# A change to a kernel

A Trainium2 kernel in Tile. Each change is traced through the code before it is run; then its result is given, and at the end why.

## The inputs

From the reference program:

~~~python
D_MODEL = 1024
BATCH = 1
SEQ = 2048
DEPTH = 1
CHUNK = 64
N_META = 16
N_MIXERS = 4
NORM_EPS = 1e-6
S5_GROUP = 16
S5_GROUPS = D_MODEL // S5_GROUP
S5_STATE = 64
S5_DT_MIN = 1e-3
S5_DT_MAX = 1e-1
RG_WIDTH = (4 * D_MODEL // 3) // 64 * 64
RG_BLOCKS = 16
RG_BLOCK = RG_WIDTH // RG_BLOCKS
RG_CONV = 4
RG_C = 8.0
SB_HEADS = 16
SB_HEAD_DIM = D_MODEL // SB_HEADS
SB_QBLOCK = 128
HG_HEADS = 8
HG_HEAD_DIM = D_MODEL // HG_HEADS
HG_BLOCK = math.gcd(CHUNK, N_META)
D_FF = (8 * D_MODEL // 3 + 127) // 128 * 128
FFN_CONV = 3
kernel_name = 'hybrid_streaming_encoder'
_first_inputs = setup_inputs
_narrow_inputs = setup_inputs
~~~

The reference program's inputs, by name, type and shape:

~~~text
x: float32 [1, 2048, 1024]
meta_tokens: float32 [16, 1024]
norm_mix: float32 [1, 1024]
norm_ffn: float32 [1, 1024]
s5_w_in: float32 [1, 1024, 1024]
s5_lam_re: float32 [1, 64, 64]
s5_lam_im: float32 [1, 64, 64]
s5_log_dt: float32 [1, 64]
s5_b_re: float32 [1, 64, 64, 16]
s5_b_im: float32 [1, 64, 64, 16]
s5_c_re: float32 [1, 64, 16, 64]
s5_c_im: float32 [1, 64, 16, 64]
s5_d: float32 [1, 1024]
s5_w_glu: float32 [1, 1024, 2048]
rg_w_in: float32 [0, 1024, 2688]
rg_conv_w: float32 [0, 4, 1344]
rg_conv_b: float32 [0, 1344]
rg_w_a: float32 [0, 16, 84, 84]
rg_b_a: float32 [0, 1344]
rg_w_i: float32 [0, 16, 84, 84]
rg_b_i: float32 [0, 1344]
rg_lambda: float32 [0, 1344]
rg_w_out: float32 [0, 1344, 1024]
sb_w_qkv: float32 [0, 1024, 3072]
sb_q_norm: float32 [0, 64]
sb_k_norm: float32 [0, 64]
sb_w_out: float32 [0, 1024, 1024]
hg_w_in: float32 [0, 1024, 4096]
hg_gamma: float32 [1, 1024]
hg_o_norm: float32 [0, 1024]
hg_w_out: float32 [0, 1024, 1024]
ffn_w_up: float32 [1, 1024, 5632]
ffn_conv_w: float32 [1, 3, 5632]
ffn_conv_b: float32 [1, 5632]
ffn_w_down: float32 [1, 2816, 1024]
~~~

## The kernel

This version passes the check below. Parts that the changes do not touch are left out, as marked.

~~~python
import itertools
import math
from contextlib import ExitStack
import concourse.bass as bass
import concourse.tile as tile
from concourse import mybir
from concourse.masks import make_identity
from concourse._compat import with_exitstack
F16 = mybir.dt.float16
F32 = mybir.dt.float32
AF = mybir.ActivationFunctionType
ALU = mybir.AluOpType
P = 128
D = 1024
DK = 8
T = 16
NCB = 8
G = 8
FF = 2816
NF = 22
EPS = 1e-6
WS = 16.0
YS = 0.25
GS = 64.0
AS = 1.0 / 16.0
def _split(v, bits):
    m, e = math.frexp(v)
    return math.ldexp(math.floor(m * 2.0 ** bits), e - bits)
TWO_PI = 2.0 * math.pi
# ... lines 30 to 32 left out
RND = 1.5 * 2.0 ** 23
PI_IN = 3.1415925
@with_exitstack
def tile_kernel(ctx: ExitStack, tc: tile.TileContext, x, meta, norm_mix, norm_ffn, w_in, lam_re, lam_im, log_dt,
                b_re, b_im, c_re, c_im, d_skip, w_glu, w_up, conv_w, conv_b, w_down, out):
    nc = tc.nc
    V, A, PE, PO, SY = nc.vector, nc.scalar, nc.tensor, nc.gpsimd, nc.sync
    x3 = x[0].rearrange("(k t) d -> t k d", t=T)
    o3 = out[0].rearrange("(k t) d -> t k d", t=T)
    const = ctx.enter_context(tc.tile_pool(name="const", bufs=1))
    dram = ctx.enter_context(tc.tile_pool(name="dram", bufs=1, space=bass.MemoryType.DRAM))
    ident = const.tile([P, P], F32, name="ident")
    make_identity(nc, ident)
    mhalf = const.tile([P, 1], F32, name="mhalf")
    V.memset(mhalf, -0.5)
    gains = const.tile([P, 16], F32, name="gains")
    cwt = const.tile([P, 4, 44], F32, name="cwt")
    yd = dram.tile([T, P, D], F32, name="yd")
    ymd = dram.tile([P, 2, NCB], F32, name="ymd")
    h1d = dram.tile([T, P, D], F32, name="h1d")
    hd = [dram.tile([8, 64, 28 * P], F16, name=f"hd{i}") for i in range(2)]
    def rstd_of(pool, ss, n, nm):
        ms = pool.tile([P, 1], F32, tag="ms", bufs=4, name=f"ms{nm}")
        PO.tensor_scalar(ms[:n], ss[:n], 1.0 / D, EPS, op0=ALU.mult, op1=ALU.add)
        r = pool.tile([P, 1], F32, tag="rs", bufs=4, name=f"rs{nm}")
        PO.tensor_tensor(r[:n], ms[:n], mhalf[:n], op=ALU.pow)
        return r
    def mm3(ps, sh, sl, mh, ml, first, last):
        PE.matmul(out=ps, lhsT=sh, rhs=mh, start=first, stop=False)
        PE.matmul(out=ps, lhsT=sh, rhs=ml, start=False, stop=False)
        PE.matmul(out=ps, lhsT=sl, rhs=mh, start=False, stop=last)
    ctx.enter_context(tc.manual_schedule())
    psum = ctx.enter_context(tc.tile_pool(name="psum", bufs=2, space=bass.MemoryType.PSUM))
    cl = ctx.enter_context(ExitStack())
    big = cl.enter_context(tc.tile_pool(name="big", bufs=1))
    gl = cl.enter_context(tc.tile_pool(name="gl", bufs=1))
    wg, yT, gps, wg_eng = [], {}, {}, [PO]
    def alloc_wg():
        wg.extend(big.tile([P, DK, 2 * D], F16, tag=f"big{i}", name=f"wg{i}") for i in range(2))
    def split_wg(i, pool, tag, bufs):
        dk, hh = divmod(i, 2)
        cs_ = slice(D * hh, D * hh + D)
        st = pool.tile([P, D], F32, tag=tag, bufs=bufs, name=f"gst{dk}_{hh}")
        PO.dma_start(out=st, in_=w_glu[0, dk * P:(dk + 1) * P, cs_])
# ... lines 77 to 85 left out
    def tile_of_step(n):
        return n // 2 + 8 * (n % 2)
    def load_y(t, tile_of, d0=0, d1=DK):
        yts[t] = tile_of("yt", [P, D], F32, f"yt{t}_{d0}")
        SY.dma_start(out=yts[t][:, 0:P * (d1 - d0)], in_=yd[tile_of_step(t), :, P * d0:P * d1])
    def prep_y(t, tile_of, d0=0, d1=DK, eng=A):
        w = P * (d1 - d0)
        if t not in yT:
            yT[t] = gl.tile([P, 2, DK, P], F16, tag="yT", bufs=2, name=f"yT_{t}")
# ... lines 95 to 103 left out
    def glu_mm(t, d0=0, d1=DK):
        if t not in gps:
            tags = ("u", "u", "v", "v") if t % 2 == 0 else ("t", "t", "y", "y")
            gps[t] = [psum.tile([P, 512], F32, tag=tags[i], name=f"g{t}_{i}") for i in range(4)]
        for dk in range(d0, d1):
            for (a, b) in ((0, 0), (0, 1), (1, 0)):
                for o in range(4):
                    PE.matmul(out=gps[t][o], lhsT=yT[t][:, a, dk], rhs=wg[b][:, dk, 512 * o:512 * o + 512],
                              start=(dk == 0 and a + b == 0), stop=(dk == DK - 1 and a == 1))
    with ExitStack() as c2:
        ld = c2.enter_context(tc.tile_pool(name="ld", bufs=2, side="right"))
        s5 = c2.enter_context(tc.tile_pool(name="s5", bufs=1, side="right"))
        hnT = [big.tile([P, DK, T, P], F16, tag=f"big{i}", name=f"hnT{i}") for i in range(2)]
        hmT = [big.tile([P, DK, T], F16, name=f"hmT{i}") for i in range(2)]
        hl = s5.tile([P, 2, 2, D], F16, tag="yf", name="hl")
        junk = s5.tile([P, D], F32, tag="Toep", name="junk")
        xslots = {}
        def load_x(r, eng):
            if r == T:
                xt = s5.tile([P, D], F32, tag="tmp", name="xm")
            elif r < 3 or r >= 13:
                tag, bufs = (("S", 2), ("S", 2), ("Z", 1))[r if r < 3 else r - 13]
                xt = s5.tile([P, D], F32, tag=tag, bufs=bufs, name=f"xt{r}")
            else:
                if r % 2:
                    tag, bufs = (("Win", 1), ("CA", 2), ("CA", 2), ("U", 2), ("U", 2))[(r - 3) // 2]
                    xslots[r // 2] = s5.tile([P, 2, D], F32, tag=tag, bufs=bufs, name=f"xs{r}")
# ... lines 131 to 134 left out
        def norm_a(r, xt):
            n = P if r < T else T
            ss = ld.tile([P, 1], F32, tag="ss", bufs=4, name=f"ss{r}")
            A.activation(junk[:n], xt[:n], AF.Square, accum_out=ss[:n])
            return rstd_of(ld, ss, n, f"a{r}")
        def norm_b(r, xt, rs):
            n = P if r < T else T
            hi, lo = hl[:n, r % 2, 0], hl[:n, r % 2, 1]
            A.activation(hi, xt[:n], AF.Copy, scale=rs[:n])
            V.scalar_tensor_tensor(lo, xt[:n], rs[:n], hi, op0=ALU.mult, op1=ALU.subtract)
            for t, s in zip(hnT if r < T else hmT, (hi, lo)):
                SY.dma_start_transpose(out=t[:, :, r, :] if r < T else t, in_=s)
        NG = NCB * G
        pre = s5.tile([P, NG, T + 1], F32, name="pre")
        pim = s5.tile([P, NG, T + 1], F32, name="pim")
        coef = s5.tile([P, 4, NG], F32, name="coef")
        asc = s5.tile([P, 7, 2, 32], F32, name="asc")
        sgn = s5.tile([P, 1], F32, name="sgn")
        eye = s5.tile([P, T], F32, name="eye")
        ddg = s5.tile([P, NCB, T], F32, name="ddg")
        def setup_load():
            gst = ld.tile([16, P], F32, tag="gst", bufs=1, name="gst")
            SY.dma_start(out=gst[0:8], in_=norm_mix[0].rearrange("(a p) -> a p", p=P))
            SY.dma_start(out=gst[8:16], in_=norm_ffn[0].rearrange("(a p) -> a p", p=P))
            return gst
        def setup(gst):
            tg = psum.tile([P, 512], F32, tag="t", name="tg")
            PE.transpose(out=tg[:, 0:16], in_=gst, identity=ident[:16, :16])
            V.tensor_scalar(gains[:, 0:8], tg[:, 0:8], WS, None, op0=ALU.mult)
            V.tensor_copy(gains[:, 8:16], tg[:, 8:16])
        def zero_kd():
            zero = ld.tile([P, 7 * T], F32, tag="zero", bufs=1, name="zero")
            V.memset(zero, 0.0)
            for i in range(2):
                SY.dma_start(out=kd[i].rearrange("h g x -> (h g) x")[:, 0:7 * T], in_=zero)
        def params():
            V.memset(sgn[0:64], 1.0)
            V.memset(sgn[64:128], -1.0)
            lst = ld.tile([64, 2, 2, 64], F32, tag="lst", bufs=1, name="lst")
# ... lines 174 to 176 left out
            ldt = ld.tile([64, 1], F32, tag="ldt", bufs=1, name="ldt")
            A.dma_start(out=ldt, in_=log_dt.rearrange("a g -> g a"))
            def tmp(nm):
                t = ld.tile([P, NG], F32, tag=f"q_{nm}", bufs=1, name=f"q_{nm}")
                return t
            ee, mag, n, s, hs, co, abm = (tmp(v) for v in ("ee", "mag", "n", "s", "hs", "co", "abm"))
            V.memset(ee, math.e)
            dt = ld.tile([64, 1], F32, tag="dt", bufs=1, name="dt")
# ... lines 185 to 187 left out
            zst = ld.tile([64, 2, 2, 64], F32, tag="zst", bufs=1, name="zst")
            V.tensor_scalar(zst, lst, dt, None, op0=ALU.mult)
            yield
            lam = ld.tile([P, 4, NG], F32, tag="lam", bufs=1, name="lam")
            tl = psum.tile([P, 4, NG], F32, tag="t", name="tl")
# ... lines 193 to 198 left out
            dcol = ld.tile([P, NCB], F32, tag="dcol", bufs=1, name="dcol")
# ... lines 200 to 245 left out
            while m < T:
# ... lines 247 to 250 left out
                w = [s5.tile([P, 2, NG, 8], F32, tag="wit", bufs=2, name=f"pw{m}_{i}") for i in range(2)]
# ... lines 252 to 260 left out
            ta = psum.tile([P, 512], F32, tag="t", name="ta")
# ... lines 262 to 267 left out
            for l in range(6):
                r0, i0 = asc[:, l, 0], asc[:, l, 1]
                t3 = ld.tile([P, 32], F32, tag="t3", bufs=1, name=f"t3_{l}")
                t4 = ld.tile([P, 32], F32, tag="t4", bufs=1, name=f"t4_{l}")
# ... lines 272 to 277 left out
        kd = [dram.tile([T, G, 23 * T], F32, name=f"kd{i}") for i in range(2)]
        ud = [dram.tile([T, P, P + 1], F32, name=f"ud{i}") for i in range(3)]
        wv = w_in[0].rearrange("(dk p) n -> p dk n", p=P)
        wt, U = {}, {}
        def load_win(cb):
            if 0 < cb < 3:
                st = s5.tile([P, DK, P], F32, tag="wit", bufs=2, name=f"wst{cb}")
            else:
                st = ld.tile([P, DK, P], F32, tag="wst", bufs=1, name=f"wst{cb}")
            SY.dma_start(out=st, in_=wv[:, :, cb * P:(cb + 1) * P])
            return st
        def split_win(cb, st):
            wp = ld.tile([P, 2, DK, 16, 8], F16, tag="win", bufs=3, name=f"win{cb}")
            ws = [wp[:, i] for i in range(2)]
            for dk in range(DK):
                src = st[:, dk].rearrange("p (g h) -> p h g", h=16)
                A.activation(ws[0][:, dk], src, AF.Copy, scale=gains[:, dk:dk + 1])
                V.scalar_tensor_tensor(ws[1][:, dk], src, gains[:, dk:dk + 1], ws[0][:, dk], op0=ALU.mult,
                                       op1=ALU.subtract)
                yield
            wt[cb] = [t.rearrange("p dk h g -> p dk (h g)") for t in ws]
        um = {}
        ump = {}
        def emit_u_meta(cbs):
            ps = psum.tile([P, len(cbs), T], F32, tag="t", name=f"um{cbs[0]}")
            for i, cb in enumerate(cbs):
                wh, wl = wt[cb]
                for dk in range(DK):
                    mm3(ps[:, i], wh[:, dk], wl[:, dk], hmT[0][:, dk], hmT[1][:, dk], dk == 0, dk == DK - 1)
                ump[cb] = ps[:, i]
        def evict_u_meta(cb):
            um[cb] = s5.tile([P, T], F32, tag="um", bufs=3, name=f"ums{cb}")
            A.activation(um[cb], ump.pop(cb)[:, ::-1], AF.Copy, scale=1.0 / WS)
# ... lines 311 to 313 left out
        def emit_u(cb, q, part=None, w=1, tag=0, dks=range(DK)):
            wh, wl = wt[cb]
            if (cb, q) not in ups:
                ups[cb, q] = psum.tile([P, 4, P], F32, tag=utags[tag], name=f"u{cb}_{q}")
            ps = ups[cb, q]
            r = slice(0, 4) if part is None else slice(part, part + w)
            rr = slice(4 * q + r.start, 4 * q + r.stop)
            for dk in dks:
                mm3(ps[:, r], wh[:, dk], wl[:, dk], hnT[0][:, dk, rr], hnT[1][:, dk, rr], dk == 0, dk == DK - 1)
        def evict_u(cb, q):
            if cb not in um:
                if cb not in ump:
                    emit_u_meta([cb])
                evict_u_meta(cb)
            tag = "us" if cb > 2 or len(done) > 11 else ("us", "us", "sta", "stb")[len(done) % 4]
            us = s5.tile([P, 4, P + 1], F32, tag=tag, bufs=2 if tag == "us" else 1, name=f"us{cb}_{q}")
            PO.tensor_copy(us[:, :, 0:1], um[cb][:, 4 * q:4 * q + 4].unsqueeze(2))
            A.activation(us[:, :, 1:P + 1], ups.pop((cb, q)), AF.Copy, scale=1.0 / WS)
            SY.dma_start(out=ud[cb % 3][4 * q:4 * q + 4].rearrange("r c k -> c r k"), in_=us)
            done.add((cb, q))
        def load_u(cb):
            U[cb] = s5.tile([P, 2, G, P + 1], F32, tag="U", bufs=2, name=f"U{cb}")
            for f in range(2):
                SY.dma_start(out=U[cb][:, f], in_=ud[cb % 3][8 * f:8 * f + 8].rearrange(
                    "r (h g) k -> (r h) g k", g=G))
        Win, CA, Toep, Bb, Z, S, WI, CS, KS = {}, {}, {}, {}, {}, {}, {}, {}, {}
        def load_bc(cb, eng=PO):
            gs = slice(G * cb, G * cb + G)
            xs = []
            for i in range(2):
                t = s5.tile([P, G, T], F32, tag=f"X{i}", name=f"X{i}_{cb}")
                for c, b in enumerate((b_re, b_im) if i == 0 else (b_im, b_re)):
                    eng.dma_start(out=t[64 * c:64 * c + 64], in_=b[0, gs].rearrange("g p h -> p g h"))
                xs.append(t)
            ct = s5.tile([P, 3, 64], F32, tag="ct", name=f"ct{cb}")
            for i, cc in enumerate((c_re, c_im, c_re)):
                eng.dma_start(out=ct[:, i], in_=cc[0, gs].rearrange("g h p -> (g h) p"))
            return xs, ct
        def gen_b(cb, xs):
            gs = slice(G * cb, G * cb + G)
            cf = [coef[:, i, gs].unsqueeze(2).to_broadcast([P, G, T]) for i in range(4)]
            bb = s5.tile([P, G + 1, T], F32, tag="bb", bufs=2, name=f"bb{cb}")
            bs = s5.tile([P, G, T], F32, tag="bs", name=f"bs{cb}")
            t1 = s5.tile([P, G, T], F32, tag="bt1", name=f"bt1_{cb}")
            t2 = s5.tile([P, G, T], F32, tag="bt2", name=f"bt2_{cb}")
# ... lines 359 to 372 left out
            for f in range(2):
                wit = s5.tile([P, G, 8, T], F32, tag="wit", bufs=2, name=f"wit{cb}_{f}")
                tm = s5.tile([P, G, 8, T], F32, tag="tmp", name=f"wtm{cb}_{f}")
# ... lines 376 to 385 left out
        def transp(cb):
            win = s5.tile([P, 2, G, P], F32, tag="Win", name=f"Win{cb}")
            for f in range(2):
                for gq in range(2):
                    pt = psum.tile([P, 4, P], F32, tag="t", name=f"wt{cb}_{f}_{gq}")
                    for i in range(4):
                        PE.transpose(out=pt[:, i], in_=WI[cb][f][:, 4 * gq + i].rearrange("p a b -> p (a b)"),
                                     identity=ident)
                    A.copy(win[:, f, 4 * gq:4 * gq + 4], pt)
            Win[cb] = win
        def transp_c(cb, ct):
            pc = psum.tile([P, 2, P], F32, tag="t", name=f"pc{cb}")
            for i in range(2):
                PE.transpose(out=pc[:, i], in_=ct[:, i:i + 2].rearrange("p a b -> p (a b)"), identity=ident)
            cs = s5.tile([P, 2, G, T], F32, tag="cs", name=f"cs{cb}")
            A.activation(cs[:, 0].rearrange("p a b -> p (a b)"), pc[:, 0], AF.Copy, scale=sgn)
            A.activation(cs[:, 1].rearrange("p a b -> p (a b)"), pc[:, 1], AF.Copy, scale=-1.0)
            CS[cb] = cs
        def gen_c(cb):
            cs = CS[cb]
            ca = s5.tile([P, G, T + 1, T], F32, tag="CA", bufs=2, name=f"CA{cb}")
            sh = [P, 4, T + 1, T]
            for gh in range(2):
                g4 = slice(4 * gh, 4 * gh + 4)
                gg = slice(G * cb + 4 * gh, G * cb + 4 * gh + 4)
                tm = s5.tile([P, 4, T + 1, T], F32, tag="tmp", name=f"ctm{cb}_{gh}")
# ... lines 412 to 420 left out
        def emit_k(cb):
            ca = CA[cb]
            kp = psum.tile([P, 2, 256], F32, tag="t", name=f"kp{cb}")
# ... lines 424 to 434 left out
            ks = s5.tile([P, 2, 256], F32, tag="ks", name=f"ks{cb}")
# ... lines 436 to 440 left out
        def load_toep(cb):
            k_ = kd[cb % 2]
            tp = s5.tile([P, G, 256], F32, tag="Toep", name=f"Toep{cb}")
            for r in range(8):
                SY.dma_start(out=tp[16 * r:16 * r + 16], in_=k_[:, :, 16 * r:16 * r + 256])
            Toep[cb] = tp
        def emit_v(cb, tag="v"):
            s = s5.tile([P, 4, 2, P], F32, tag="S", bufs=2, name=f"S{cb}")
            for q2 in range(2):
                vp = psum.tile([P, 2, 2, P], F32, tag=tag, name=f"vp{cb}_{q2}")
# ... lines 451 to 461 left out
        def cstep(cb, l, dst, src, n, nm):
# ... lines 463 to 465 left out
            ta = s5.tile([P, 4, 2, 64], F32, tag="sta", name=f"sta{nm}")
            tb = s5.tile([P, 4, 2, 64], F32, tag="stb", name=f"stb{nm}")
# ... lines 468 to 489 left out
        def emit_z(cb):
            z = s5.tile([P, G, P], F32, tag="Z", name=f"Z{cb}")
            for c in range(2):
                for e in range(2):
                    SY.dma_start(out=z.rearrange("p (q e) k -> p e q k", e=2)[64 * c:64 * c + 64, e],
                                 in_=S[cb][64 * e:64 * e + 64, :, c])
            Z[cb] = z
        def emit_y(cb, mid=None):
            u, tp, ca, z = U[cb], Toep[cb], CA[cb], Z[cb]
            mp = psum.tile([P, 2], F32, tag="y", name=f"mp{cb}")
# ... lines 500 to 506 left out
            mf = s5.tile([P, 2], F32, tag="mf", name=f"mf{cb}")
            A.activation(mf, mp, AF.Gelu_apprx_tanh)
            A.dma_start(out=ymd[:, :, cb], in_=mf)
            yf = s5.tile([P, T, G, T], F32, tag="yf", name=f"yf{cb}")
            for gp in range(4):
                yp = psum.tile([P, 2, 256], F32, tag="y", name=f"yp{cb}_{gp}")
# ... lines 513 to 524 left out
        def drive(*gens):
            gens = list(gens)
            while gens:
                for g in list(gens):
                    if next(g, 0) == 0:
                        gens.remove(g)
        cst = s5.tile([44, 4, P], F32, tag="ks", name="cst")
        def load_cst():
            for i in range(4):
                src = conv_w[0, i] if i < 3 else conv_b[0]
                SY.dma_start(out=cst[:, i], in_=src.rearrange("(a p) -> a p", p=P))
# ... lines 536 to 604 left out
        tcv = psum.tile([P, 4, 44], F32, tag="t", name="tcv")
# ... lines 606 to 611 left out
        NY = (5, 7)
        def s5_tile(kind, shape, dt, nm):
            if kind == "yt" and nm == "yt0_0":
                return ld.tile(shape, dt, tag="wst", bufs=1, name=nm)
            tag, bufs = ("us", 2) if kind == "yh" else ("U", 2) if nm[2] == "1" else ("S", 2)
            return s5.tile(shape, dt, tag=tag, bufs=bufs, name=nm)
        def wg_load(i):
            wgs.append(split_wg(i, ld, "win", 3))
            next(wgs[i])
        def wg_split(i0, i1, eng=PO):
            for i in range(i0, i1):
                wg_eng[0] = eng
                next(wgs[i], 0)
                if i + 3 < 16:
                    wg_load(i + 3)
# ... lines 627 to 630 left out
            def uq(i, dks=range(DK)):
                if i < len(take):
                    emit_u(*take[i], dks=dks)
                    if DK - 1 in dks:
                        evict_u(*take[i])
# ... lines 636 to 687 left out
    hc2 = ctx.enter_context(tc.tile_pool(name="hc2", bufs=1, side="right"))
    hc = [hc2.tile([P, 28, 8, 64], F16, name=f"hc{i}") for i in range(2)]
    m2T = hc2.tile([P, DK, 4], F16, name="m2T")
    fw = ctx.enter_context(tc.tile_pool(name="fw", bufs=1, side="right"))
    NP = NF // 2
    units, loads, users = [], [], {}
    for kb_ in range(2):
        ms_ = range(2 * NP)
        seq_ = [(0, 1), (0, 2), (1, 1), (1, 2), (0, 4), (0, 7), (0, 5), (0, 6), (0, 3)] if kb_ == 0 else []
        for m in ms_:
            seq_ += [(m, i) for i in (1, 2, 6, 7, 4, 5, 3) if (m, i) not in seq_]
        units += [("u", kb_, m, i) for m, i in seq_]
        units += [("d", 2 * kb_ + r, f, n2) for r in range(2) for f in range(NF) for n2 in range(2)]
    for k, x_, m, i in units:
        need = [("d", x_, m)] if k == "d" else [("u", x_, m, 0)] + [("u", x_, m, 1)] * (i not in (1, 2))
        for l in need:
            users[l] = (k, x_, m, i)
            if l not in loads:
                loads.append(l)
    wst, wc, wtmp, ring, w_los, tdone = {}, {}, {}, {}, [], set()
    pos = {"load": 0, "unit": 0}
    uindex = {u: i for i, u in enumerate(units)}
    NR = 9
    NA = 4
    NW = 4
    def w_load():
        if pos["load"] < len(loads):
            l = loads[pos["load"]]
            t = wst[l] = fw.tile([P, D], F32, tag="wst", bufs=NW, name=f"fst{pos['load']}")
            if l[0] == "u":
                m, ab = divmod(l[2], 2)
                c = 2 * m + NF * ab + l[3]
                SY.dma_start(out=t.rearrange("p (dk n) -> p dk n", n=P),
                             in_=w_up[0].rearrange("(dk p) n -> p dk n", p=P)[:, :, c * P:(c + 1) * P])
            else:
                SY.dma_start(out=t, in_=w_down[0, l[2] * P:(l[2] + 1) * P])
            pos["load"] += 1
    def w_chain(x_, m):
        if (x_, m) not in tdone:
            tdone.add((x_, m))
            w_flush()
            s0, s1 = wst["u", x_, m, 0], wst["u", x_, m, 1]
            lo_, hi_ = slice(0, 512), slice(512, 1024)
            tm = wtmp[x_, m] = fw.tile([P, 512], F32, tag="wtmp", bufs=1, name=f"wtmp{x_}_{m}")
            PO.tensor_tensor(tm, s1[:, lo_], s0[:, lo_], op=ALU.subtract)
            PO.tensor_tensor(s1[:, lo_], s1[:, hi_], s1[:, lo_], op=ALU.subtract)
            PO.tensor_tensor(s0[:, lo_], s1[:, lo_], s0[:, lo_], op=ALU.add)
            PO.tensor_tensor(s0[:, hi_], s0[:, hi_], s0[:, lo_], op=ALU.subtract)
    def w_unit():
        n = pos["unit"]
        if n >= len(units):
            return
        pos["unit"] += 1
        k, x_, m, i = units[n]
        if k == "u":
            st = [wst[l] for l in (("u", x_, m, 0), ("u", x_, m, 1)) if l in wst]
            lo_, hi_ = slice(0, 512), slice(512, 1024)
            if i not in (1, 2):
                w_chain(x_, m)
            src = {1: (0, lo_), 2: (0, hi_), 6: (0, lo_), 7: (1, lo_), 4: (0, hi_), 3: (1, hi_)}.get(i)
            src = wtmp.pop((x_, m)) if i == 5 else st[src[0]][:, src[1]]
        else:
            src = wst["d", x_, m][:, 512 * i:512 * i + 512]
        sl_ = n % NR
        w = wc[units[n]] = (fw if sl_ < NA else ring[0]).tile([P, 2, 512], F16, tag=f"wc{sl_}", bufs=1, name=f"wc{n}")
        A.activation(w[:, 0], src, AF.Copy, scale=GS)
        w_los.append((w, src, units[n]))
    def w_flush():
        while w_los:
            w, src, u = w_los.pop(0)
            V.scalar_tensor_tensor(w[:, 1], src, GS, w[:, 0], op0=ALU.mult, op1=ALU.subtract)
            for l in [l for l in wst if users[l] == u]:
                del wst[l]
                w_load()
    def w_units(upto):
        w_flush()
        while pos["unit"] <= upto:
            if pos["unit"] >= len(units):
                return
            w_unit()
    with ExitStack() as c3:
        gp = c3.enter_context(tc.tile_pool(name="gp", bufs=2, side="right"))
        x2 = {}
        def load_x2(t):
            if t < T:
                x2[t] = gp.tile([P, D], F32, tag="x2", name=f"x2_{t}")
                PO.dma_start(out=x2[t], in_=x3[tile_of_step(t)])
        hns = {}
        def split2(dst, src):
            A.copy(dst[:, 0], src)
            V.tensor_tensor(dst[:, 1], src, dst[:, 0], op=ALU.subtract)
        def glu_post(t):
            pt, h1 = gps.pop(t), x2.pop(t)
            j, odd = divmod(t, 2)
            sg = gp.tile([P, D], F32, tag="sg", bufs=1, name=f"sg{t}")
            ss = gp.tile([P, 1], F32, tag="ss", name=f"ss2_{t}")
# ... lines 784 to 791 left out
            hn = hns[t] = gp.tile([P, D], F32, tag="hn", name=f"hn{t}")
            V.scalar_tensor_tensor(hn, h1, rs, gfr, op0=ALU.mult, op1=ALU.mult)
            n = 20 if odd else 8
            hl = gp.tile([P, 2, n, P], F16, tag=f"hl{odd}", bufs=1, name=f"hl{t}")
# ... lines 796 to 798 left out
            def turn(c0, c1):
                if odd and t < T - 1:
                    if c1 < 28:
                        return
                    c0 = 8
                for i in range(2):
                    SY.dma_start_transpose(out=hc[i][:, c0:c1, j, :], in_=hf[0:64, i, P * (c0 - b0):P * (c1 - b0)])
# ... lines 806 to 827 left out
        ytm, xm = (gp.tile(sh, F32, tag=nm, bufs=1, name=nm) for sh, nm in (([P, 2, DK], "ytm"), ([16, P], "xm")))
        def meta_load():
            for b in range(2):
                for tt in range(2):
                    SY.dma_start(out=ytm[64 * b:64 * b + 64, tt],
                                 in_=ymd.rearrange("(i t h) b cb -> b t i h cb", t=2, h=16)[b, tt])
            SY.dma_start(out=xm, in_=meta[14:16].rearrange("t (c p) -> (t c) p", p=P))
        def glu_meta():
            ym = gp.tile([P, DK, 2, 2], F16, tag="ym", bufs=1, name="ym")
# ... lines 837 to 839 left out
            pm = psum.tile([P, 16, 4], F32, tag="u", name="gm")
# ... lines 841 to 847 left out
            px = psum.tile([P, 16], F32, tag="v", name="pxm")
            PE.transpose(out=px, in_=xm, identity=ident[:16, :16])
            gm = gp.tile([P, 16, 4], F32, tag="gms", bufs=1, name="gms")
            A.activation(gm, pm, AF.Copy, scale=1.0 / (GS * YS))
            gs = gp.tile([P, 16, 2], F32, tag="gss", bufs=1, name="gss")
            V.tensor_tensor(gs, gm[:, :, 0:2], gm[:, :, 2:4], op=ALU.add)
            hm = gp.tile([P, DK, 2], F32, tag="hm", bufs=1, name="hm")
            sq = gp.tile([P, DK, 2], F32, tag="sq", bufs=1, name="sqm")
# ... lines 856 to 859 left out
            sm = gp.tile([P, 2], F32, tag="sm", bufs=1, name="sm")
            V.tensor_reduce(sm, sq.rearrange("p c t -> p t c"), axis=mybir.AxisListType.X, op=ALU.add)
            return hm, sm
        def glu_meta2(hm, sm):
            one = gp.tile([P, P], F32, tag="sg", bufs=1, name="one")
            V.memset(one, 1.0)
            pr = psum.tile([P, 2], F32, tag="t", name="prm")
            PE.matmul(out=pr, lhsT=one, rhs=sm, start=True, stop=True)
            rm = gp.tile([P, 2], F32, tag="rm", bufs=1, name="rm")
            V.tensor_scalar(rm, pr, 1.0 / D, EPS, op0=ALU.mult, op1=ALU.add)
            PO.tensor_tensor(rm, rm, mhalf.to_broadcast([P, 2]), op=ALU.pow)
            V.tensor_tensor(hm, hm, rm.unsqueeze(1).to_broadcast([P, DK, 2]), op=ALU.mult)
            V.tensor_tensor(hm, hm, gains[:, 8:16].unsqueeze(2).to_broadcast([P, DK, 2]), op=ALU.mult)
            A.copy(m2T[:, :, 0:2], hm)
            V.tensor_tensor(m2T[:, :, 2:4], hm, m2T[:, :, 0:2], op=ALU.subtract)
        def gp_tile(kind, shape, dt, nm):
            return gp.tile(shape, dt, tag=kind, name=nm)
        gfr = gp.tile([P, D], F32, tag="gfr", bufs=1, name="gfr")
        PO.dma_start(out=gfr, in_=norm_ffn.to_broadcast([P, D]))
# ... lines 879 to 893 left out
        for t in range(1, T):
# ... lines 895 to 904 left out
            if t == T - 1:
                cl.close()
                ring[0] = fl = ctx.enter_context(tc.tile_pool(name="fl", bufs=2))
# ... lines 908 to 915 left out
    fa = ctx.enter_context(tc.tile_pool(name="fa", bufs=1))
    fp = ctx.enter_context(tc.tile_pool(name="fp", bufs=2, side="right"))
    act = fa.tile([P, NF, T, 64], F32, name="act")
    act16 = act.rearrange("p f a b -> p f (a b)").bitcast(F16).rearrange("p f (i n) -> p f i n", i=2)
    halo = fa.tile([P, 44, 2], F32, name="halo")
    BLK = {1: 0, 2: 4, 6: 20, 5: 8, 7: 12, 4: 16, 3: 24}
    tagc = itertools.cycle("uvt")
    bank, hus, t8s, pms, evict = {}, {}, {}, {}, {}
    LU, LD = 6, 5
    queue, clock = {}, [0]
    def later(d, fn):
        queue.setdefault(clock[0] + d, []).append(fn)
    def tick():
        clock[0] += 1
        for fn in queue.pop(clock[0], []):
            fn()
    def halo_mm(w, k0, pm):
        w = w.rearrange("p a (dk n) -> p a dk n", n=P)
        for d in range(4):
            PE.matmul(out=pm, lhsT=w[:, 0, d], rhs=m2T[:, k0 + d], start=d == 0, stop=False)
        for d in range(4):
            PE.matmul(out=pm[:, 0:2], lhsT=w[:, 1, d], rhs=m2T[:, k0 + d, 0:2], start=False, stop=d == 3)
    def conv(kb, m, e):
        n, ab = divmod(m, 2)
        f = 2 * n + e
        c = f + NF * ab
        hu = hus[m, e]
        y = act[:, f] if ab == 0 else fp.tile([P, T, 64], F32, tag="yb", name=f"y{kb}_{m}_{e}")
        A.activation(y, hu[:, 2:18], AF.Identity, bias=cwt[:, 3, c:c + 1], scale=cwt[:, 2, c:c + 1])
        A.copy(hu[:, 0:2, 1:64], hu[:, 16:18, 0:63])
        if kb == 0:
            PO.tensor_copy(halo[:, c], hu[:, 16:18, 63])
        def taps():
            V.scalar_tensor_tensor(y, hu[:, 1:17], cwt[:, 1, c:c + 1], y, op0=ALU.mult, op1=ALU.add)
            V.scalar_tensor_tensor(y, hu[:, 0:16], cwt[:, 0, c:c + 1], y, op0=ALU.mult, op1=ALU.add)
            if ab:
                V.scalar_tensor_tensor(y, act[:, f], AS, y, op0=ALU.mult, op1=ALU.mult)
        later(4, taps)
        if ab == 0:
            later(6, lambda: A.activation(y, y, AF.Silu))
        else:
            yf_ = y.rearrange("p a b -> p (a b)")
            later(6, lambda: A.copy(act16[:, f, 0], yf_))
            later(8, lambda: V.tensor_tensor(act16[:, f, 1], yf_, act16[:, f, 0], op=ALU.subtract))
    def up(kb, m, i):
        w = wc.pop(("u", kb, m, i))
        pb = bank[m, i] = psum.tile([P, 8, 64], F32, tag=next(tagc), name=f"p{kb}_{m}_{i}")
        w4 = w.rearrange("p a (dk n) -> p a dk n", n=P)
        for d in range(4):
            b = BLK[i] + d
            mm3(pb, w4[:, 0, d], w4[:, 1, d], hc[0][:, b], hc[1][:, b], d == 0, d == 3)
        n, ab = divmod(m, 2)
        if i == 1:
            for e in range(2):
                hus[m, e] = fl.tile([P, 18, 64], F32, tag=f"hu{e}", name=f"hu{kb}_{m}_{e}")
            evict[m] = [1, 2, 6, 7, 4, 5, 3]
        h0, h1 = hus[m, 0], hus[m, 1]
        if kb == 0:
            if i in (1, 5):
                pms[m, i] = psum.tile([P, 8], F32, tag="y", name=f"pm{m}_{i}")
            if i == 1:
                halo_mm(w, 0, pms[m, 1][:, 0:4])
            elif i == 2:
                halo_mm(w, 4, pms[m, 1][:, 4:8])
                ta = t8s[m] = fl.tile([P, 8], F32, tag="t8a", name=f"t8a{m}")
                A.copy(ta, pms.pop((m, 1)))
                q = fl.tile([P, 4], F32, tag="t4", bufs=1, name=f"t4a{m}")
                PO.tensor_tensor(q, ta[:, 0:4], ta[:, 4:8], op=ALU.add)
                PO.tensor_tensor(h0[:, 0:2, 0], q[:, 0:2], q[:, 2:4], op=ALU.add)
            elif i == 5:
                halo_mm(w, 0, pms[m, 5][:, 0:4])
                halo_mm(wc["u", kb, m, 3], 4, pms[m, 5][:, 4:8])
                ta = t8s.pop(m)
                tb = fl.tile([P, 8], F32, tag="t8b", bufs=1, name=f"t8b{m}")
                A.copy(tb, pms.pop((m, 5)))
                q = fl.tile([P, 4], F32, tag="t4", bufs=1, name=f"t4b{m}")
                PO.tensor_tensor(q, ta[:, 0:4], tb[:, 0:4], op=ALU.add)
                PO.tensor_tensor(q, q, tb[:, 4:8], op=ALU.add)
                PO.tensor_tensor(h1[:, 0:2, 0], q[:, 0:2], q[:, 2:4], op=ALU.add)
        elif i == 1:
            for e in range(2):
                PO.tensor_copy(hus[m, e][:, 0:2, 0], halo[:, 2 * n + NF * ab + e])
        while evict[m] and (m, evict[m][0]) in bank:
            combine(kb, m, evict[m].pop(0), h0, h1)
    def combine(kb, m, i, h0, h1):
        a_, b_ = slice(2, 10), slice(10, 18)
        pb = bank.pop((m, i))
# ... lines 1003 to 1010 left out
        elif i == 4:
            V.tensor_tensor(h0[:, b_], pb, h1[:, b_], op=ALU.add)
            conv(kb, m, 0)
        elif i == 5:
            for s_ in (a_, b_):
                V.tensor_tensor(h1[:, s_], pb, h1[:, s_], op=ALU.add)
        elif i == 3:
            V.tensor_tensor(h1[:, a_], pb, h1[:, a_], op=ALU.add)
            conv(kb, m, 1)
    for kb in range(2):
        for u in [u for u in units if u[0] == "u" and u[1] == kb]:
            w_units(uindex[u] + LU)
            up(*u[1:])
            tick()
        if kb == 0:
            for b0, b1 in ((0, 8), (8, 12), (20, 24), (12, 16), (16, 20), (24, 28)):
                for i in range(2):
                    SY.dma_start_transpose(out=hc[i][:, b0:b1].rearrange("p b j k -> p b (j k)"),
                                           in_=hd[i].rearrange("j k c -> (j k) c")[:, P * b0:P * b1])
        for r in range(2):
            x_ = 2 * kb + r
            po = [psum.tile([P, 512], F32, tag="uuvvttyy"[i], name=f"po{x_}_{i}") for i in range(8)]
            hr = {}
            def load_hr(t4):
                j0 = 8 * r + 2 * t4
                hr[t4] = (fp, fp, fl, fl)[t4].tile([P, D], F32, tag=("yb", "yb", "hu0", "hu1")[t4], name=f"hr{x_}_{t4}")
                for jj in range(2):
                    PO.dma_start(out=hr[t4][64 * jj:64 * jj + 64], in_=h1d[j0 + jj, 64 * kb:64 * kb + 64])
            def down_mm(f, t4, n2):
                w = wc["d", x_, f, n2]
                cs_ = slice(P * (4 * r + t4), P * (4 * r + t4 + 1))
                mm3(po[2 * t4 + n2], act16[:, f, 0, cs_], act16[:, f, 1, cs_], w[:, 0], w[:, 1], f == 0, f == NF - 1)
            for f in range(NF - 2):
                tick()
                w_units(uindex["d", x_, f, 1] + LD)
                if f == 4:
                    for t4 in range(4):
                        load_hr(t4)
                for t4 in range(4):
                    for n2 in range(2):
                        down_mm(f, t4, n2)
            w_units(uindex["d", x_, NF - 1, 1] + LD)
            for t4 in range(4):
                for n2 in range(2):
                    for f in range(NF - 2, NF):
                        down_mm(f, t4, n2)
            for t4 in range(4):
                j0 = 8 * r + 2 * t4
                h = hr.pop(t4)
                for n2 in range(2):
                    cs_ = slice(512 * n2, 512 * n2 + 512)
                    V.scalar_tensor_tensor(h[:, cs_], po[2 * t4 + n2], 1.0 / (GS * AS), h[:, cs_], op0=ALU.mult,
                                           op1=ALU.add)
                for jj in range(2):
                    A.dma_start(out=o3[j0 + jj, 64 * kb:64 * kb + 64], in_=h[64 * jj:64 * jj + 64])
_INS = ['x', 'meta_tokens', 'norm_mix', 'norm_ffn', 's5_w_in', 's5_lam_re', 's5_lam_im', 's5_log_dt', 's5_b_re',
        's5_b_im', 's5_c_re', 's5_c_im', 's5_d', 's5_w_glu', 'ffn_w_up', 'ffn_conv_w', 'ffn_conv_b', 'ffn_w_down']
_OUTS = [((1, 2048, 1024), 'float32')]
def kernel(**inputs):
# ... lines 1070 to 1076 left out
    for name in _INS:
        a = _np.ascontiguousarray(inputs[name])
        arrays[f"in_{name}_dram"] = a
        args.append(nc.dram_tensor(f"in_{name}_dram", a.shape, _mybir.dt.from_np(a.dtype), kind="ExternalInput").ap())
    for i, (shape, dtype) in enumerate(_OUTS):
        dt = _mybir.dt.from_np(_np.dtype(dtype))
        args.append(nc.dram_tensor(f"out_{i}_dram", shape, dt, kind="ExternalOutput").ap())
# ... lines 1084 to 1089 left out
~~~

## The check

Each version is built for the chip and then run in the instruction-level simulator with its race detector on. The run must end, and the outputs must be finite and agree with the reference within bounds. A version can fail by a data race, a semaphore race, a deadlock, NaN or inf, wrong values, a read of memory that it has not written, or a refusal by the build. The simulator fills memory that was never written with NaN and refuses most reads of bytes that still belong to an earlier tile. Tile gives a tile its slot at its first write; tiles of one tag take their slots in the order in which the code first writes them, while other ready work may be reordered; a deadlock over slots is found when the kernel is built.

## Change 1, to the kernel above

~~~diff
--- before.py
+++ after.py
@@ -689,7 +689,7 @@
     hc = [hc2.tile([P, 28, 8, 64], F16, name=f"hc{i}") for i in range(2)]
     m2T = hc2.tile([P, DK, 4], F16, name="m2T")
     fw = ctx.enter_context(tc.tile_pool(name="fw", bufs=1, side="right"))
-    NP = NF // 2
+    NP = NH = NF // 2
     units, loads, users = [], [], {}
     for kb_ in range(2):
         ms_ = range(2 * NP)
@@ -697,11 +697,14 @@
         for m in ms_:
             seq_ += [(m, i) for i in (1, 2, 6, 7, 4, 5, 3) if (m, i) not in seq_]
         units += [("u", kb_, m, i) for m, i in seq_]
-        units += [("d", 2 * kb_ + r, f, n2) for r in range(2) for f in range(NF) for n2 in range(2)]
-    for k, x_, m, i in units:
-        need = [("d", x_, m)] if k == "d" else [("u", x_, m, 0)] + [("u", x_, m, 1)] * (i not in (1, 2))
+        units += [("d", kb_, s, j, i) for s, n in ((0, 2), (1, 2), (2, 2), (3, 1)) for j in range(NH) for i in range(n)]
+    for u in units:
+        if u[0] == "u":
+            need = [u[:3] + (0,)] + [u[:3] + (1,)] * (u[3] not in (1, 2))
+        else:
+            need = [u[:4] + (0,)] + [u[:4] + (1,)] * (u[2] == 2)
         for l in need:
-            users[l] = (k, x_, m, i)
+            users[l] = u
             if l not in loads:
                 loads.append(l)
     wst, wc, wtmp, ring, w_los, tdone = {}, {}, {}, {}, [], set()
@@ -720,7 +723,14 @@
                 SY.dma_start(out=t.rearrange("p (dk n) -> p dk n", n=P),
                              in_=w_up[0].rearrange("(dk p) n -> p dk n", p=P)[:, :, c * P:(c + 1) * P])
             else:
-                SY.dma_start(out=t, in_=w_down[0, l[2] * P:(l[2] + 1) * P])
+                s, j, i = l[2:]
+                wd = w_down[0].rearrange("(a j p) (b n) -> j p a b n", a=2, p=P, n=512)[j]
+                if s == 3:
+                    SY.dma_start(out=t, in_=w_down[0, j * P:(j + 1) * P])
+                elif i == 0:
+                    SY.dma_start(out=t.rearrange("p (a n) -> p a n", a=2), in_=wd[:, :, int(s == 0)])
+                else:
+                    SY.dma_start(out=t[:, 0:512], in_=wd[:, 1, 1])
             pos["load"] += 1
     def w_chain(x_, m):
         if (x_, m) not in tdone:
@@ -738,16 +748,25 @@
         if n >= len(units):
             return
         pos["unit"] += 1
-        k, x_, m, i = units[n]
-        if k == "u":
+        lo_, hi_ = slice(0, 512), slice(512, 1024)
+        if units[n][0] == "u":
+            k, x_, m, i = units[n]
             st = [wst[l] for l in (("u", x_, m, 0), ("u", x_, m, 1)) if l in wst]
-            lo_, hi_ = slice(0, 512), slice(512, 1024)
             if i not in (1, 2):
                 w_chain(x_, m)
             src = {1: (0, lo_), 2: (0, hi_), 6: (0, lo_), 7: (1, lo_), 4: (0, hi_), 3: (1, hi_)}.get(i)
             src = wtmp.pop((x_, m)) if i == 5 else st[src[0]][:, src[1]]
         else:
-            src = wst["d", x_, m][:, 512 * i:512 * i + 512]
+            k, kb, s, j, i = units[n]
+            t = wst[k, kb, s, j, 0]
+            if s == 2:
+                src = t[:, hi_ if i == 0 else lo_]
+                PO.tensor_tensor(src, src, wst[k, kb, s, j, 1][:, lo_], op=ALU.add)
+            elif i == 1:
+                src = t[:, hi_ if s == 0 else lo_]
+            else:
+                src, oth = (t[:, lo_], t[:, hi_]) if s in (0, 3) else (t[:, hi_], t[:, lo_])
+                PO.tensor_tensor(src, src, oth, op=ALU.add if s == 3 else ALU.subtract)
         sl_ = n % NR
         w = wc[units[n]] = (fw if sl_ < NA else ring[0]).tile([P, 2, 512], F16, tag=f"wc{sl_}", bufs=1, name=f"wc{n}")
         A.activation(w[:, 0], src, AF.Copy, scale=GS)
@@ -916,7 +935,8 @@
     fa = ctx.enter_context(tc.tile_pool(name="fa", bufs=1))
     fp = ctx.enter_context(tc.tile_pool(name="fp", bufs=2, side="right"))
     act = fa.tile([P, NF, T, 64], F32, name="act")
-    act16 = act.rearrange("p f a b -> p f (a b)").bitcast(F16).rearrange("p f (i n) -> p f i n", i=2)
+    actr = act.rearrange("p f (r a) b -> p f r (a b)", r=2)
+    act16 = actr.bitcast(F16).rearrange("p f r (i n) -> p f r i n", i=2)
     halo = fa.tile([P, 44, 2], F32, name="halo")
     BLK = {1: 0, 2: 4, 6: 20, 5: 8, 7: 12, 4: 16, 3: 24}
     tagc = itertools.cycle("uvt")
@@ -945,18 +965,34 @@
         A.copy(hu[:, 0:2, 1:64], hu[:, 16:18, 0:63])
         if kb == 0:
             PO.tensor_copy(halo[:, c], hu[:, 16:18, 63])
+        yr = y.rearrange("p (r a) b -> p r (a b)", r=2)
         def taps():
             V.scalar_tensor_tensor(y, hu[:, 1:17], cwt[:, 1, c:c + 1], y, op0=ALU.mult, op1=ALU.add)
             V.scalar_tensor_tensor(y, hu[:, 0:16], cwt[:, 0, c:c + 1], y, op0=ALU.mult, op1=ALU.add)
-            if ab:
+            if ab and f < NH:
+                for r, dst in ((0, yr[:, 0]), (1, actr[:, f, 1])):
+                    V.scalar_tensor_tensor(dst, actr[:, f, r], AS, yr[:, r], op0=ALU.mult, op1=ALU.mult)
+            elif ab:
                 V.scalar_tensor_tensor(y, act[:, f], AS, y, op0=ALU.mult, op1=ALU.mult)
+        def hi(r):
+            A.copy(act16[:, f, r, 0], yr[:, r])
+        def lo(r):
+            V.tensor_tensor(act16[:, f, r, 1], yr[:, r], act16[:, f, r, 0], op=ALU.subtract)
+        def add11():
+            for i in range(2):
+                PO.tensor_tensor(yr[:, 0], yr[:, 0], act16[:, f - NH, 0, i], op=ALU.add)
         later(4, taps)
         if ab == 0:
             later(6, lambda: A.activation(y, y, AF.Silu))
+        elif f < NH:
+            later(6, lambda: hi(0))
+            later(8, lambda: lo(0))
         else:
-            yf_ = y.rearrange("p a b -> p (a b)")
-            later(6, lambda: A.copy(act16[:, f, 0], yf_))
-            later(8, lambda: V.tensor_tensor(act16[:, f, 1], yf_, act16[:, f, 0], op=ALU.subtract))
+            later(6, add11)
+            later(6, lambda: hi(1))
+            later(8, lambda: lo(1))
+            later(8, lambda: hi(0))
+            later(9, lambda: lo(0))
     def up(kb, m, i):
         w = wc.pop(("u", kb, m, i))
         pb = bank[m, i] = psum.tile([P, 8, 64], F32, tag=next(tagc), name=f"p{kb}_{m}_{i}")
@@ -1017,52 +1053,116 @@
         elif i == 3:
             V.tensor_tensor(h1[:, a_], pb, h1[:, a_], op=ALU.add)
             conv(kb, m, 1)
+    mixt = [h[:, 24:28].rearrange("p b j k -> p (b j k)").bitcast(F32).rearrange("p (a n) -> p a n", a=2) for h in hc]
+    mixc = itertools.count()
+    def mix(op, dst, a, b):
+        (fd, rd), (fa_, ra), (fb, rb) = dst, a, b
+        k = next(mixc) % 2
+        s_, t_ = mixt[0][:, k], mixt[1][:, k]
+        if op == ALU.add and ra:
+            V.tensor_tensor(s_, actr[:, fa_, ra], act16[:, fb, rb, 0], op=op)
+            V.tensor_tensor(s_, s_, act16[:, fb, rb, 1], op=op)
+        else:
+            PO.tensor_tensor(t_, act16[:, fa_, ra, 1], act16[:, fb, rb, 1], op=op)
+            V.tensor_tensor(s_, act16[:, fa_, ra, 0], act16[:, fb, rb, 0], op=op)
+            V.tensor_tensor(s_, s_, t_, op=ALU.add)
+        A.copy(act16[:, fd, rd, 0], s_)
+        later(1, lambda: V.tensor_tensor(act16[:, fd, rd, 1], s_, act16[:, fd, rd, 0], op=ALU.subtract))
+    STAGES = [[((0, 0), ("12", 1), ("22", 1)), ((NH, 0), ("12", 1), ("11", -1))],
+              [((NH, 1), ("11", 1), ("21", 1)), ((0, 1), ("21", 1), ("22", -1))],
+              [((NH, 0), ("11", 1)), ((0, 0), ("11", 1), ("22", 1))],
+              [((0, 1), ("22", 1))]]
+    FIRST = {"12": 0, "22": 0, "11": 0, "21": 1}
+    LAST = {"12": 0, "21": 1, "11": 2, "22": 3}
+    CTAG = {"12": (fl, "hu1"), "21": (fl, "hu1"), "11": (fl, "hu0"), "22": (fp, "yb")}
+    def down(kb):
+        rows = slice(64 * kb, 64 * kb + 64)
+        h4, o4 = (d.rearrange("(t e) k d -> e k t d", e=2) for d in (h1d, o3))
+        res = {}
+        def part(c, q):
+            r, n = int(c[0]) - 1, int(c[1]) - 1
+            return slice(4 * r + 2 * q, 4 * r + 2 * q + 2), slice(512 * n, 512 * n + 512)
+        def load_res(c):
+            for q in range(2):
+                tt, cs_ = part(c, q)
+                pool, tag = CTAG[c]
+                res[c, q] = pool.tile([P, 2, 512], F32, tag=tag, name=f"res{kb}_{c}_{q}")
+                for e in range(2):
+                    PO.dma_start(out=res[c, q][64 * e:64 * e + 64], in_=h4[e, rows, tt, cs_])
+        def store_res(c, q, t):
+            tt, cs_ = part(c, q)
+            for e in range(2):
+                A.dma_start(out=o4[e, rows, tt, cs_][:, t], in_=res[c, q][64 * e:64 * e + 64, t])
+        for s, prods in enumerate(STAGES):
+            n = len(prods)
+            tags = ["ut", "ut", "vy", "vy"] if n == 2 else "utut"
+            po = {(t4, i): psum.tile([P, 512], F32, tag=tags[t4][i], name=f"po{kb}_{s}_{t4}_{i}")
+                  for t4 in range(4) for i in range(n)}
+            def step(j):
+                for _ in range(n):
+                    tick()
+                w_units(uindex["d", kb, s, j, n - 1] + LD)
+                if s == 0:
+                    mix(ALU.add, (j, 1), (j, 1), (j + NH, 1))
+                    if j >= 3:
+                        mix(ALU.add, (j - 3, 0), (j - 3, 0), (j - 3 + NH, 1))
+                elif s == 1:
+                    if j + 8 < NH:
+                        mix(ALU.add, (j + 8, 0), (j + 8, 0), (j + 8 + NH, 1))
+                    mix(ALU.subtract, (j + NH, 0), (j + NH, 0), (j, 0))
+                elif s == 2:
+                    mix(ALU.subtract, (j, 1), (j, 1), (j, 0))
+                if j == 6:
+                    for c in ("11", "12", "22", "21"):
+                        if FIRST[c] == s:
+                            load_res(c)
+            def down_mm(j, t4, i):
+                f0, r = prods[i][0]
+                w = wc["d", kb, s, j, i]
+                cs_ = slice(P * t4, P * t4 + P)
+                mm3(po[t4, i], act16[:, f0 + j, r, 0, cs_], act16[:, f0 + j, r, 1, cs_], w[:, 0], w[:, 1], j == 0,
+                    j == NH - 1)
+            if s == 3 and kb == 0:
+                turn_hd(24, 28)
+            banks = [(t4, i) for t4 in range(4) for i in range(n)]
+            step(0)
+            step(1)
+            for t4, i in banks:
+                for j in range(2):
+                    down_mm(j, t4, i)
+            for j in range(2, NH - 2):
+                step(j)
+                for t4, i in banks:
+                    down_mm(j, t4, i)
+            step(NH - 2)
+            step(NH - 1)
+            w_flush()
+            for t4, i in banks:
+                for j in range(NH - 2, NH):
+                    down_mm(j, t4, i)
+                for c, sign in prods[i][1:]:
+                    h = res[c, t4 // 2][:, t4 % 2]
+                    V.scalar_tensor_tensor(h, po[t4, i], sign / (GS * AS), h, op0=ALU.mult, op1=ALU.add)
+                if i == n - 1:
+                    for c in LAST:
+                        if LAST[c] == s:
+                            if s < 3:
+                                later(2, lambda c=c, t4=t4: store_res(c, t4 // 2, t4 % 2))
+                            else:
+                                store_res(c, t4 // 2, t4 % 2)
+    def turn_hd(b0, b1):
+        for i in range(2):
+            SY.dma_start_transpose(out=hc[i][:, b0:b1].rearrange("p b j k -> p b (j k)"),
+                                   in_=hd[i].rearrange("j k c -> (j k) c")[:, P * b0:P * b1])
     for kb in range(2):
         for u in [u for u in units if u[0] == "u" and u[1] == kb]:
             w_units(uindex[u] + LU)
             up(*u[1:])
             tick()
         if kb == 0:
-            for b0, b1 in ((0, 8), (8, 12), (20, 24), (12, 16), (16, 20), (24, 28)):
-                for i in range(2):
-                    SY.dma_start_transpose(out=hc[i][:, b0:b1].rearrange("p b j k -> p b (j k)"),
-                                           in_=hd[i].rearrange("j k c -> (j k) c")[:, P * b0:P * b1])
-        for r in range(2):
-            x_ = 2 * kb + r
-            po = [psum.tile([P, 512], F32, tag="uuvvttyy"[i], name=f"po{x_}_{i}") for i in range(8)]
-            hr = {}
-            def load_hr(t4):
-                j0 = 8 * r + 2 * t4
-                hr[t4] = (fp, fp, fl, fl)[t4].tile([P, D], F32, tag=("yb", "yb", "hu0", "hu1")[t4], name=f"hr{x_}_{t4}")
-                for jj in range(2):
-                    PO.dma_start(out=hr[t4][64 * jj:64 * jj + 64], in_=h1d[j0 + jj, 64 * kb:64 * kb + 64])
-            def down_mm(f, t4, n2):
-                w = wc["d", x_, f, n2]
-                cs_ = slice(P * (4 * r + t4), P * (4 * r + t4 + 1))
-                mm3(po[2 * t4 + n2], act16[:, f, 0, cs_], act16[:, f, 1, cs_], w[:, 0], w[:, 1], f == 0, f == NF - 1)
-            for f in range(NF - 2):
-                tick()
-                w_units(uindex["d", x_, f, 1] + LD)
-                if f == 4:
-                    for t4 in range(4):
-                        load_hr(t4)
-                for t4 in range(4):
-                    for n2 in range(2):
-                        down_mm(f, t4, n2)
-            w_units(uindex["d", x_, NF - 1, 1] + LD)
-            for t4 in range(4):
-                for n2 in range(2):
-                    for f in range(NF - 2, NF):
-                        down_mm(f, t4, n2)
-            for t4 in range(4):
-                j0 = 8 * r + 2 * t4
-                h = hr.pop(t4)
-                for n2 in range(2):
-                    cs_ = slice(512 * n2, 512 * n2 + 512)
-                    V.scalar_tensor_tensor(h[:, cs_], po[2 * t4 + n2], 1.0 / (GS * AS), h[:, cs_], op0=ALU.mult,
-                                           op1=ALU.add)
-                for jj in range(2):
-                    A.dma_start(out=o3[j0 + jj, 64 * kb:64 * kb + 64], in_=h[64 * jj:64 * jj + 64])
+            for b0, b1 in ((0, 8), (8, 12), (20, 24), (12, 16), (16, 20)):
+                turn_hd(b0, b1)
+        down(kb)
 _INS = ['x', 'meta_tokens', 'norm_mix', 'norm_ffn', 's5_w_in', 's5_lam_re', 's5_lam_im', 's5_log_dt', 's5_b_re',
         's5_b_im', 's5_c_re', 's5_c_im', 's5_d', 's5_w_glu', 'ffn_w_up', 'ffn_conv_w', 'ffn_conv_b', 'ffn_w_down']
 _OUTS = [((1, 2048, 1024), 'float32')]
~~~

### Trace

1. Hunks in order.
- `NH` = 11 is named. The down units become `("d", kb, s, j, i)` with 2, 2, 2, 1 units per `j` in stages 0 to 3, and `users` maps each load to its last unit.
- `w_load` reads halves of `w_down` into `wst` tiles (4 slots).
- `w_unit` forms sums and differences of those halves on PO, in place.
- `act16` is split by row half: `[P, f, r, i, 512]`.
- `conv` keeps A21 in float32, and adds A11 into A12 for `f >= NH`.
- `down`, `mix` and `turn_hd` replace the old down loop. `mixt` lies over `hc[0]` and `hc[1]` blocks 24:28, result tiles take tags hu0, hu1 and yb, and PSUM tags are u, t, v, y. The transposes of blocks 24:28 move to `s == 3 and kb == 0`.

2. Weights. `wd` is p, a, b, n. Stage 0 loads `wd[:, :, 1]`, so lo = B12 and hi = B22; unit 0 gives B12-B22 and unit 1 gives B22. Stage 1 loads B11, B21 and gives B21-B11, then B11. Stage 2 adds B22 from a second tile, giving B21+B22 and B11+B22. Stage 3 gives B11+B12. These are the seven Strassen factors. Row count 2816 = 2·11·128, so the shapes agree.

3. Left operands. Stage 0 uses (0,0) = A11 and (NH,0) = A11+A12 from `add11`. Stage 1 uses (NH,1) = A22 and (0,1) = A21+A22 from the stage 0 mix, whose float32 branch reads `actr[:, fa_, ra]`, which `taps` left as A21. Stage 2 uses (NH,0) = (A11+A12)-(A11+A22) = A12-A22 and (0,0) = A11+A22. Stage 3 uses (A21+A22)-(A11+A22) = A21-A11. The signs in `STAGES` match, so the algebra closes.

4. Are operands overwritten too early? In stage 0 `j-3` is mixed at step j: step 3 mixes 0 after `down_mm(0)`; step 10 mixes 7 while only 9 and 10 remain unread. Entries 8 to 10 of A11 are mixed in stage 1 steps 0 to 2, after stage 0's products, and the subtraction needs entry 8 only at step 8. Closed by `if j + 8 < NH`.

5. Delayed conv work. The last conv, f = 21, queues `lo(0)` nine ticks out. One tick follows in the up loop and two in each stage 0 step, so it runs at step 3. Its operand is first used by the products after step 10, and by the mix at step 10.

6. Weight slots. At stage 2, `w_units(idx(j,1)+5)` reaches unit (j+3, 0). Its call handles (j+2, 1) and (j+3, 0), which hold two tiles each: exactly the four of `NW = 4`, since the flush at the start freed those of j+1. At the tail, steps 9 and 10 reach nine units from (9,0), equal to `NR = 9`, and the ring's previous user belongs to j = 8, already multiplied. No wait cycle is visible here.

7. PSUM and result tiles. With n = 2 the tags give two each of u, t, v, y, so eight banks. "12" uses both hu1 slots at stage 0; its stores run by `later(2)` in the first step of stage 1, before "21" takes hu1 at `j == 6`. "11" stores run by the second step of stage 3, before the next hu0 tile. A 1024-element tile fits the 1152-element hu slots. The new PO operands are all SBUF, as PO cannot touch PSUM.

8. Scratch of `mix`. Blocks 24:28 hold 4·512 float16 = 4096 bytes, or two float32 rows of 512 per `hc`. `k` alternates. The deferred line is `later(1, lambda: V.tensor_tensor(act16[:, fd, rd, 1], s_, act16[:, fd, rd, 0], op=ALU.subtract))`. Within a stage the next `step` ticks before mixing, so two mixes per step never collide.

9. Does the deferred read also finish before the transposes? In stage 2, `step(10)` ticks first and then mixes (10,1), queueing the low part for the next tick. After it come only `w_flush`, `down_mm`, the result adds and the queueing of the "11" stores by `later(2)`; none of them ticks. Stage 3 then opens with `if s == 3 and kb == 0: turn_hd(24, 28)`, ahead of `step(0)`. That issues SY transposes over the whole of both scratch blocks. Only afterwards does `step(0)` call `tick()`, which issues the subtraction reading `s_`.

10. Which half is it? Mixes number 11+8 in stage 0, 3+11 in stage 1 and 11 in stage 2, 44 in all. The last has count 43, so `k = 1`, float16 blocks 26 and 27 of `hc[0]`. The transpose covers them. Tile orders conflicting accesses by the traced program, so this is no race: the subtraction waits for the transposes and reads transposed activations as float32.

11. What does that value become? `act16[:, 10, 1, 1]` gets garbage minus the high part, so hi + lo is the garbage rather than A21-A11. A float16 pair read as float32 takes its exponent from the high float16: 1.0 (0x3C00) reads near 0.008, 6.0 (0x4600) near 8192, and 7.5 (0x4780) reads 65536, past the float16 range. The lost float32 bits cannot be recovered, and stage 3 multiplies this operand at j = 10.

12. Do such magnitudes occur? Unit i = 3 multiplies the raw `s1` high half, which in the Winograd form set by `w_chain` pairs with A11+A12-A21-A22. `hn` is RMS-normalised times the gain; with gains near one, four nearly independent terms give a deviation near 2. The lines forming these sums in `glu_post` are left out, so this is an estimate. The slice has 128·512 = 65536 float32 words; beyond 3.75 deviations about eleven are expected. Their write into float16 would become inf, and the product with weights of both signs gives inf or NaN in block C22 for `kb = 0`. If the range were smaller, the outputs would still be grossly wrong.

13. Remaining places. `kb == 1` issues no transpose, so its last mix reads intact scratch. The `hc` blocks below 24 are transposed before `down(0)` as before.

14. Forecast: the misplaced transpose at the start of stage 3 for `kb = 0` is certain in traced order. It destroys `s_` before the last low-part subtraction. The likeliest first sign is inf from float16 overflow, then NaN in the output; finite wrong values are the alternative.

Verdict before the run: it produces NaN or inf (chance of passing: 5 in 100).

### Result

The version produced NaN or inf.

~~~text
NonfiniteError: the PE array's copy of I-12804's weights has 8815 nonfinite elements, 53.802490234375%
~~~

## Trying a fix

Step 9's ordering leaves `act16[:, 10, 1, 1]` built from transposed activations. Its 128 by 128 slices are `lhsT` in stage 3, likely I-12804's weights; 8815 of 16384 is the printed 53.802490234375%. That exceeds step 12's estimate, which likely assumed too small a range for `hc`.

~~~diff
--- before.py
+++ after.py
@@ -1123,8 +1123,8 @@
                 mm3(po[t4, i], act16[:, f0 + j, r, 0, cs_], act16[:, f0 + j, r, 1, cs_], w[:, 0], w[:, 1], j == 0,
                     j == NH - 1)
+            banks = [(t4, i) for t4 in range(4) for i in range(n)]
+            step(0)
             if s == 3 and kb == 0:
                 turn_hd(24, 28)
-            banks = [(t4, i) for t4 in range(4) for i in range(n)]
-            step(0)
             step(1)
             for t4, i in banks:
~~~

The tick in stage 3's `step(0)` now issues the last low-part subtraction before the transposes, so Tile makes them wait for its read of `s_`. Stage 3 mixes nothing, and `kb == 1` reads the blocks only later. No tile or slot is added. The remaining risk is the high nonfinite share: another source of inf or NaN may lie behind this one. Chance of passing: 77 in 100.

The patched version passed the check.

The run bears out the order of events: with the call behind `step(0)` the check passes, so no second source of inf or NaN showed. It does not test why the nonfinite share was so high; that remark in the try is a guess. The patch cures the fault and keeps the whole change, giving up only the transposes' place ahead of `step(0)`'s work. A `tick()` ahead of the old call should also serve. The patched version was not run on a chip.

## Why change 1 failed

The rule comes from the code: a deferred reader must be traced before its bytes are rewritten, because Tile orders conflicting accesses as the program lists them. Before the change these lines needed no such care: `hc[0][:, 24:28]` held only transposed activations, no scratch lay over it, and its refill was issued ahead of the down products. A chip would be harmed too, since the correctly synchronised program itself computes from wrong data (not run).

The trace in hindsight. Steps 9 and 10 decided it; the recount agrees: 19 + 14 + 11 = 44 mixes, the last with count 43, `k = 1`, float16 blocks 26 and 27 of `hc[0]`.

Step 12's size is far off: "beyond 3.75 deviations about eleven are expected" in 65536 words, where the message shows 8815 in one tile of 16384. Its "deviation near 2" was a guess that took gains near one; for a normal spread, a threshold of 7.5 and 53.8% would imply about 12 (likely, not run).

The first result settles the doubt between overflow and finite wrong values. Step 5 mixes up two halves, without harm to its conclusion: `lo(0)` writes `act16[:, 21, 0, 1]`, while the mix at step 10 of stage 0 reads `act16[:, 21, 1]`, whose low part `lo(1)` writes one tick earlier, also in step 3; the first mix that reads the `r = 0` half is that at step 10 of stage 1. The patched version shares the algebra, slots and tags that steps 2, 3, 6 and 7 closed, so those held in this run. No second fault showed.

To carry over. When a change lays scratch over a buffer that is refilled later and defers a read of that scratch to a later tick, trace the last deferred read across the stage boundary and check that its tick comes before the refill in program order.
